# A change to a kernel

A Trainium2 kernel in raw Bass. Each change is traced through the code before it is run; then its result is given, and at the end why.

## The inputs

From the reference program:

~~~python
D_MODEL = 1024
BATCH = 1
SEQ = 512
DEPTH = 4
N_MIXERS = 3
EPS = 1e-6
N_GLA = (DEPTH + 2) // 3
N_SGU = (DEPTH + 1) // 3
N_FOX = DEPTH // 3
GLA_HEADS = 4
GLA_DK = D_MODEL // (2 * GLA_HEADS)
GLA_DV = D_MODEL // GLA_HEADS
GLA_KD = GLA_HEADS * GLA_DK
GLA_VD = GLA_HEADS * GLA_DV
GLA_RANK = 16
GLA_NORMALIZER = 16.0
GLA_CHUNK = 64
GLA_IN = 2 * GLA_KD + 2 * GLA_VD + GLA_RANK
SGU_WIDTH = D_MODEL
SGU_GROUPS = 4
SGU_GDIM = SGU_WIDTH // SGU_GROUPS
SGU_CHUNK = 128
SGU_IN = 3 * SGU_WIDTH
FOX_HEADS = 16
FOX_DH = 64
FOX_AD = FOX_HEADS * FOX_DH
FOX_BLOCK = 128
FOX_IN = 4 * FOX_AD + FOX_HEADS
FORGET_BIAS_INIT = 2.0
DEPTH_2 = 2
N_MIXERS_2 = 2
NEG_INF = -1e30
MIX_WIDTH = D_MODEL
TOK_WIDTH = 3 * MIX_WIDTH // 4
MEM_WIDTH = MIX_WIDTH // 4
DILATED_GROUPS = ((128, 1), (512, 4), (2048, 16))
ATT_HEAD_DIM = 64
ATT_HEADS = TOK_WIDTH // ATT_HEAD_DIM
HEADS_PER_GROUP = ATT_HEADS // len(DILATED_GROUPS)
BAND_BLOCK = 64
REL_BUCKETS = 32
REL_MAX_DIST = 1024
def setup_inputs(seed=0):
    out = dict(first_inputs(seed))
    for name, value in second_inputs(seed + 1).items():
        if name != "x":
            out[name + "_2"] = value
    return out
def setup_inputs(seed=0):
    import zlib
    import numpy as np
    out = dict(_drawn_inputs(seed))
    spreads = {}
    factors = {'fox_b_f': 75.176, 'dn_out_norm_2': 19.72, 'fox_g_q': 3.718, 'fox_g_k': 3.915}
    for name, (base, spread) in spreads.items():
        noise = np.random.default_rng([zlib.crc32(name.encode()), seed]).standard_normal(out[name].shape)
        drawn = base * np.exp(spread * noise) if base else spread * noise
        out[name] = jnp.asarray(drawn.astype(out[name].dtype))
    for name, factor in factors.items():
        out[name] = (out[name] * factor).astype(out[name].dtype)
    return out
~~~

## The kernel

This version passes the check below. Parts that the changes do not touch are left out, as marked.

~~~python
import itertools
from contextlib import ExitStack
import concourse.bass as bass
from concourse import mybir
F32 = mybir.dt.float32
F32R = mybir.dt.float32r
I8 = mybir.dt.int8
BF16 = mybir.dt.bfloat16
ALU = mybir.AluOpType
ACT = mybir.ActivationFunctionType
AX = mybir.AxisListType.X
P = 128
S = 512
TT = S // P
D = 1024
KT = D // P
# ... lines 17 to 24 left out
LEVELS = [1, 2, 4, 8, 16, 32, 64]
SG, SGD = 4, 256
FH, FD = 16, 64
AH, AHG = 12, 4
# ... lines 29 to 31 left out
MH, MD, ML = 4, 64, 256
NH = 6
# ... lines 34 to 41 left out
def program(nc, io, out):
    ctx = ExitStack()
    with ctx:
# ... lines 45 to 50 left out
        PS = ctx.enter_context(nc.psum_tensor("PS", [P, 8, 512], F32))
        x = sb("x", [P, TT, D])
        with nc.sbuf_tensor("hT_a", [P, KT, S], F32) as hT_a, nc.sbuf_tensor("hT_b", [P, KT, S], F32) as hT_b:
            pass
        hT_hi = sb("hT_hi", [P, KT, S], F32R)
        hT_lo = sb("hT_lo", [P, KT, S], F32R)
        with nc.sbuf_tensor("w_raw", [P, NS, CK, BW], F32) as w_raw:
# ... lines 58 to 71 left out
        with nc.sbuf_tensor("tmp_r", [P, 2, BW], F32R) as tmp_r, nc.sbuf_tensor("ajunk_r", [P, BW], F32R) as ajunk_r:
# ... lines 73 to 89 left out
        def then_dve(ins):
            own["dve"] += 1
            ins.then_inc(dve_own, 1)
            nc.vector.wait_ge(dve_own, own["dve"])
# ... lines 94 to 159 left out
        def dve_feed(upto):
            for n in range(fed.dve, min(upto + 1, len(chunks))):
                m = width(n)
                nc.vector.wait_ge(w_hidone, n + 1)
                nc.vector.tensor_tensor(w_lo[:, n % NS, :, 0:m], w_raw[:, n % NS, :, 0:m],
                                        w_hi[:, n % NS, :, 0:m].bitcast(F32), ALU.subtract).then_inc(w_lodone, 1)
# ... lines 166 to 182 left out
        def pe_block(b, forms, a_hi, a_lo, act_ready=None):
# ... lines 184 to 212 left out
        def small_dve(n, m):
# ... lines 214 to 217 left out
            nc.vector.tensor_tensor(small_lo[:, :, 0:m], small_raw[:, :, 0:m],
                                    small_hi[:, :, 0:m].bitcast(F32), ALU.subtract).then_inc(small.split, 1)
        def small_project(n, m, bank=1):
# ... lines 221 to 441 left out
                                               in1=by4(vcol("pre", KT * s)), op0=ALU.add, op1=ALU.mult).then_inc(modc_done, 1)
        operand_split = sem("operand_split")
        trans = sig("trans", "out sd sdx xn tr ev sp")
# ... lines 445 to 450 stand in the diff
        def pre_act_rows(q, xw, src, nt):
            for t in range(nt):
                nc.scalar.wait_ge(*xw(t))
# ... lines 454 to 469 left out
        def pre_dve_cols(q, a_hi, a_lo, nt):
            for k in range(KT):
                nc.vector.wait_ge(q.pre.hf, q.kb + k + 1)
                then_dve(nc.vector.tensor_copy(a_hi[:, k, :], hf[:, k % 2, 0:nt * P]))
                nc.vector.tensor_tensor(a_lo[:, k, :], hf[:, k % 2, 0:nt * P], a_hi[:, k, :].bitcast(F32),
                                        ALU.subtract).then_inc(q.pre.split, 1)
# ... lines 476 to 483 left out
        def trans_pe(cur, nxt, L):
# ... lines 485 to 492 left out
            def out_half(t, h):
                for e, (n, c) in enumerate(cur.ob.win[h]):
                    if t == 0:
                        t_.wait_ge(w_lodone, n + 1)
                        if cur.out_ready:
                            t_.wait_ge(*cur.out_ready(c))
# ... lines 499 to 508 left out
            if cur:
                early = cur.ob.body[0:4 if cur.mid else 2]
                ready, late = (z.before for z in sorted(cur.ob.half, key=lambda z: z.before.ev))
                for e, (n, h, c) in enumerate(cur.ob.body):
                    t_.wait_ge(w_lodone, n + 1)
                    if cur.out_ready:
                        t_.wait_ge(*cur.out_ready(c))
                    if e == 0:
                        t_.wait_ge(ps_evac, ready.ev)
                    if e >= len(early):
                        for t in range(TT):
# ... lines 520 to 526 stand in the diff
                        if cur.mid:
                            cur.mid()
                    if e == len(early) - 1:
                        if cur.mid:
                            if L < DEPTH:
# ... lines 532 to 539 stand in the diff
                    for h in range(2):
                        out_half(t, h)
                        if nxt and t >= 2 and h == 0:
# ... lines 543 to 545 left out
            if not cur:
# ... lines 547 to 592 left out
        def trans_act(cur, nxt, L):
            a = nc.scalar
            n0 = TT * L
            def squares(t):
                if t < TT - 1:
                    a.wait_ge(trans.out, (TT - 1) * (L - 1) + t + 1)
                else:
                    a.wait_ge(w_used, cur.ob.last + 1)
# ... lines 601 to 658 left out
        def trans_dve(cur, nxt, L):
            v = nc.vector
            n0 = TT * L
            def post(t):
                n = n0 - TT + t
                y = (nxt.xn if nxt else tail_junk)[:, t, :]
                if t == 0:
                    v.wait_ge(*cur.g_ready)
# ... lines 667 to 678 left out
            def split(t):
# ... lines 680 to 683 left out
                v.tensor_tensor(hT_lo[:, :, ts], th, hT_hi[:, :, ts].bitcast(F32), ALU.subtract).then_inc(trans.sp, 1)
# ... lines 685 to 714 left out
        def gla_layer(i, j):
# ... lines 716 to 764 left out
            def pe():
# ... lines 766 to 784 left out
                def finish():
                    pe_.wait_ge(q.szd, KT * (j + 1))
                    pe_mod(i + 1, (2, 3, 1))
# ... lines 788 to 937 left out
            def pool():
                p = nc.gpsimd
                pool_mod(i + 1, 28)
                for h, g in heads:
                    p.wait_ge(q.b_done, g + 1)
                    bt = b_(h).rearrange("p (t s) -> p t s", t=TT)
                    for l in range(NE):
# ... lines 945 to 953 left out
                        if l == 0:
                            p.tensor_tensor(e.rearrange("p (t s) -> p t s", t=TT),
                                            bt[:, :, P - 1:P].to_broadcast([P, TT, P]), bt, ALU.subtract).then_inc(q.e, 1)
# ... lines 957 to 962 left out
                        p.tensor_tensor(ev[:, :, 0, :], ref, bv[:, :, 0, :], ALU.subtract).then_inc(q.e, 1)
# ... lines 964 to 968 left out
            def dve():
# ... lines 970 to 1011 left out
                for h, g in heads:
                    def copy_level(l):
                        c = NE * g + l
                        v.wait_ge(*((q.pe_e, c + 1) if l else (q.dg, g + 1)))
                        mask = ident[:].bitcast(mybir.dt.int32) if l == 0 else lvl[:, l - 1, :]
# ... lines 1017 to 1072 left out
        def sgu_layer(i, j):
# ... lines 1074 to 1102 left out
            def pe():
# ... lines 1104 to 1116 left out
                def finish():
                    pe_mod(i + 1, (0, 1, 2))
# ... lines 1119 to 1143 left out
            def act():
                a = nc.scalar
                for n, b in enumerate(wb):
                    act_feed(ahead(b))
                    a.wait_ge(w_used, b.last + 1)
                    src = PS[:, bank_set(b):bank_set(b) + 4, :]
                    if b in (V0, V1):
                        a.activation(r.v[:, :, n * BW:(n + 1) * BW], src, ACT.Gelu_apprx_tanh).then_inc(ps_evac, 1)
                    elif b in (U0, U1):
                        f = 0 if b is U0 else 4
                        a.activation(r.usT[:, f:f + 4, :], src, ACT.Gelu_apprx_tanh).then_inc(ps_evac, 1)
                    else:
                        if b is Z1:
                            a.wait_ge(q.us, 1)
                        a.activation(r.zt[:], src, ACT.Silu).then_inc(ps_evac, 1)
                    if b is V1:
                        a.wait_ge(q.st_done, 1)
                        a.activation(r.rs[:], r.mv[:, :, 1], ACT.Sqrt).then_inc(q.lsd, 1)
            def pool():
                def mask():
# ... lines 1164 to 1236 left out
        su = sig("su", "sc ttr ex scl pt pts pv po")
        fox_s = sig("fox", "cols lz f1 F_done flat FR0 FR1 FR2 FR3 cm cmb bones")
        def norm_heads(base, n_tiles, per, bank, banks, sums, sq, tile, gain, rows_at, spread):
            nr = per * n_tiles
            W = P // per
            rr, rhi, rlo = (z[0:nr] for z in rows_at)
            def pe():
                t_ = nc.tensor
                for n in range(n_tiles):
                    t_.wait_ge(lens.sq, base.sq + n + 1)
                    t_.matmul(PS[0:nr, bank, :], sums[:, nr - per * n:2 * nr - per * n], sq(n), start=n == 0,
                              stop=n == n_tiles - 1).then_inc(lens.sum, 1)
                t_.wait_ge(lens.rows, base.rows + 1)
                for n in range(n_tiles):
                    if n >= 2:
                        t_.wait_ge(lens.nrm, base.nrm + n - 1)
                    t_.matmul(PS[:, banks[n % 2], :], spread(n), rhi, start=True, stop=False)
                    t_.matmul(PS[:, banks[n % 2], :], spread(n), rlo, start=False, stop=True).then_inc(lens.sum, 1)
            def act(src):
                for n in range(n_tiles):
                    if n >= 2:
                        nc.scalar.wait_ge(lens.sum, base.sum + n - 1)
                    nc.scalar.activation(sq(n), src(n), ACT.Square, scale=float(W) ** -0.5 if per == 2 else 1.0).then_inc(lens.sq, 1)
                nc.scalar.wait_ge(lens.sum, base.sum + n_tiles)
                nc.scalar.activation(rr, PS[0:nr, bank, :], ACT.Sqrt, bias=eps[0:nr]).then_inc(lens.root, 1)
            def dve():
                v = nc.vector
                v.wait_ge(lens.root, base.root + 1)
                then_dve(v.reciprocal(rr, rr))
                then_dve(v.tensor_copy(rhi, rr))
                v.tensor_tensor(rlo, rr, rhi.bitcast(F32), ALU.subtract).then_inc(lens.rows, 1)
                for n in range(n_tiles):
                    v.wait_ge(lens.sum, base.sum + n_tiles + n + 1)
                    v.scalar_tensor_tensor(out=tile(n), in0=tile(n), scalar=gain(n), in1=PS[:, banks[n % 2], :],
                                           op0=ALU.mult, op1=ALU.mult).then_inc(lens.nrm, 1)
            return Group(pe=pe, act=act, dve=dve)
        def fox_layer(i, j):
# ... lines 1274 to 1280 left out
            r = region(f"fox{j}", qT=([P, KT, S],), kT=([P, KT, S],), v=([P, TT, D],), szT=([P, KT, S],),
                       FR=([P, 4, S],), cm=([P, P],),
                       mask=([P, P], BF16), unit=([P, P], BF16), sums=([P, 4 * FH],), gains=([P, 8],),
# ... lines 1284 to 1289 left out
            sq = [r.szT[:, n, :] for n in range(4, 8)] + [Pb[:, 0, :], Pb[:, 1, :], PT[:, 1, :], root]
# ... lines 1291 to 1328 left out
            def pe():
# ... lines 1330 to 1370 left out
                def finish():
                    pe_mod(i + 1, (0, 1, 2))
# ... lines 1373 to 1548 left out
        def softmax_units(units, u0, s0, p0, buf):
# ... lines 1550 to 1553 left out
            def pe(gate, late=None, between=None):
# ... lines 1555 to 1559 left out
                def turn(w):
                    t_.wait_ge(*((su.scl, w.norm_n) if w.norm else (su.ex, w.u + 1)))
                    if w.u >= 2:
                        t_.wait_ge(su.pts, w.u - 1)
                    for k in range(w.n // P):
                        mm = t_.transpose(PS[:, 3 + w.u % 2, k * P:(k + 1) * P], Pb[:, w.u % 3, k * P:(k + 1) * P], ident[:])
                    mm.then_inc(su.pt, 1)
                def values(w):
                    t_.wait_ge(su.pts, w.u + 1)
                    if w.first and w.pair >= 2:
                        t_.wait_ge(su.po, w.pair - 1)
# ... lines 1571 to 1574 left out
                    mm.then_inc(su.pv, 1)
# ... lines 1576 to 1591 left out
            def act(out_view, between=None):
                a = nc.scalar
                def evac(w):
                    a.wait_ge(su.pt, w.u + 1)
                    if w.u >= 2:
                        a.wait_ge(su.pv, w.u - 1)
                    a.activation(PT[:, w.u % 2, 0:w.n], PS[:, 3 + w.u % 2, 0:w.n], ACT.Copy).then_inc(su.pts, 1)
                def take(w):
                    a.wait_ge(su.pv, w.u + 1)
                    dst, src = out_view(w, PS[:, 5 + w.pair % 2, :])
                    a.activation(dst, src, ACT.Copy).then_inc(su.po, 1)
                for u, w in enumerate(units):
                    a.wait_ge(su.ttr, w.u + 1)
                    p = Pb[:, w.u % 3, 0:w.n]
                    a.activation(p, p, ACT.Exp, scale=-1.0, bias=w.nm, accum_out=w.den).then_inc(su.ex, 1)
                    if u >= 1:
                        evac(units[u - 1])
                    if u >= 2 and units[u - 2].last:
                        take(units[u - 2])
                    if between:
                        between(u)
                evac(units[-1])
                if units[-2].last:
                    take(units[-2])
                take(units[-1])
            def dve(between=None):
                v = nc.vector
                def scale(w):
                    if not w.norm:
                        return
                    v.wait_ge(su.ex, w.u + 1)
                    then_dve(v.reciprocal(w.rd, w.den))
                    p = Pb[:, w.u % 3, 0:w.n]
                    v.tensor_scalar(p, p, w.rd, None, ALU.mult).then_inc(su.scl, 1)
                for u, w in enumerate(units):
                    v.wait_ge(su.sc, w.u + 1)
                    if w.u >= 3:
                        v.wait_ge(su.pt, w.u - 2)
                    v.tensor_tensor_reduce(out=Pb[:, w.u % 3, 0:w.n], in0=PS[:, w.u % 3, 0:w.n], in1=w.bias, scale=-1.0,
                                           scalar=-NEG, op0=ALU.add, op1=ALU.min, accum_out=w.nm).then_inc(su.ttr, 1)
                    if u >= 1:
                        scale(units[u - 1])
                    if between:
                        between(u)
                scale(units[-1])
# ... lines 1637 to 1651 left out
        def att_layer(l):
# ... lines 1653 to 1656 left out
            r = region("att", qk=([P, 12, S],), v=([P, TT, 3 * AHG * 64],), qm=([P, 2, S],), mk=([P, 2, ML],),
                       mv=([P, 2, ML],), B0=([P, AHG, 3 * P],), B1=([P, AHG, P],), B2=([P, AHG, P],), zero=([P, ML],),
                       oT=([P, KT, S],), P=([P, 3, 3 * P],), PT=([P, 2, 3 * P],), nd=([P, 2, AH, TT],), W=([P, TT, AH],), own=([P, TT],),
# ... lines 1660 to 1689 left out
            for pair in range(AH // 2):
                for t, e in itertools.product(range(TT), range(2)):
# ... lines 1692 to 1694 left out
                    if g == 0:
# ... lines 1696 to 1698 left out
                        tiles = range(lo, hi)
                    else:
                        k = ORDER[g](r.qk[rows, 6 + h // 2, :], t)
                        bias = (r.B1, r.B2)[g - 1][:, hh, :]
                        tiles = (t,)
# ... lines 1704 to 1735 left out
            def pe():
# ... lines 1737 to 1782 left out
                def natural_order():
                    for t in range(TT):
                        mm = t_.matmul(PS[:, 7, 64 * t:64 * t + 64], hf[:, 1, t * P:(t + 1) * P], r.nd[:, :, AHG:AH, :], start=True, stop=True)
                    mm.then_inc(q.rt, 1)
# ... lines 1787 to 1796 left out
                def between(u):
                    if u in FILL_AT:
                        fill(*FILL_AT[u])
                    if u == 17:
                        t_.wait_ge(*fill_taken(3))
                    if u == NU - 2:
                        t_.wait_ge(*fill_taken(5))
                    if u == NU - 1:
                        t_.wait_ge(*fill_taken(6))
                    if u == NU + 1:
                        t_.wait_ge(*fill_taken(7))
                        natural_order()
                    if u >= NU + 6 and u % 2 == 0:
                        weight_rows((u - NU - 6) // 2)
                t_.wait_ge(q.ready, 2)
                soft.pe([(ps_evac, qk2.ev), (q.toe, 16 * AH)], (ps_evac, v0.ev), between)
                t_.wait_ge(su.po, AH // 2 + 2)
                t_.wait_ge(q.wb, AH // 2)
            def act():
# ... lines 1816 to 1854 left out
                def between(u):
                    if u in TAKE_AT:
                        fill_take(TAKE_AT[u])
                    if u in FEED_AT:
                        act_feed(FEED_AT[u])
                    if u == NU + 3:
                        a.wait_ge(q.e1, 1)
                        a.activation(r.Ex, r.Ex, ACT.Exp, scale=-1.0).then_inc(q.e2, 1)
# ... lines 1863 to 1870 left out
            def dve():
# ... lines 1872 to 1881 left out
                def lowest():
                    v.wait_ge(q.rt, 1)
# ... lines 1884 to 1906 left out
                def gate(n):
                    v.wait_ge(q.wrow, n + 1)
                    v.wait_ge(su.po, n + 1)
                    v.tensor_tensor(hf[:, n % 2, :], PS[:, 7, :], r.oT[:, n, :], ALU.mult).then_inc(q.wb, 1)
                    v.wait_ge(q.wb, n + 1)
                    then_dve(v.tensor_copy(hT_hi[:, n, :], hf[:, n % 2, :]))
                    v.tensor_tensor(hT_lo[:, n, :], hf[:, n % 2, :], hT_hi[:, n, :].bitcast(F32), ALU.subtract).then_inc(q.os, 1)
                def between(u):
                    if u - 1 in FEED_AT:
                        dve_feed(FEED_AT[u - 1])
                    if u == NU + 3:
                        lowest()
                    if u == NU + 4:
                        weights()
                        v.wait_ge(w_used, qm.last + 1)
                    if u >= NU + 8 and u % 2 == 0:
                        gate((u - NU - 8) // 2)
# ... lines 1924 to 1926 left out
                for n in (6, 7):
                    v.wait_ge(su.po, n + 1)
                    then_dve(v.tensor_copy(hT_hi[:, n, :], r.oT[:, n, :]))
                    v.tensor_tensor(hT_lo[:, n, :], r.oT[:, n, :], hT_hi[:, n, :].bitcast(F32), ALU.subtract).then_inc(q.os, 1)
            return Group(q=q, load=load, pe=pe, act=act, pool=pool, dve=dve)
        ffn_s = sig("ffn", "sg hid")
        def ffn_layer(l, m):
# ... lines 1934 to 1949 left out
            def pe():
                for b in wb[1:]:
                    pe_block(b, T_forms(b), hT_hi, hT_lo)
            def act():
                a = nc.scalar
                for n, b in enumerate(wb):
                    act_feed(ahead(b))
                    a.wait_ge(w_used, b.last + 1)
                    if n:
                        a.wait_ge(ps_evac, wb[n - 1].ev)
                    dst, src = evac_pair(b, 0, 2, r.sg[:])
                    a.activation(dst, src, ACT.Silu).then_inc(q.sg, 1)
            def pool():
                pool_gain(l, io["norm_ffn_post_2"][m:m + 1])
            def dve():
                v = nc.vector
                for n, b in enumerate(wb):
                    dve_feed(ahead(b))
                    v.wait_ge(q.sg, NB * m + n + 1)
                    if m + n:
                        v.wait_ge(q.hid, NB * m + n)
                    dst, src = evac_pair(b, 2, 4, hf)
                    v.tensor_tensor(dst, evac_pair(b, 0, 2, r.sg[:])[0], src, ALU.mult).then_inc(ps_evac, 1)
                    v.wait_ge(ps_evac, b.ev)
                    hi = r.hi[:, 2 * n:2 * n + 2, :]
                    then_dve(v.tensor_copy(hi, hf[:]))
                    v.tensor_tensor(r.lo[:, 2 * n:2 * n + 2, :], hf[:], hi.bitcast(F32), ALU.subtract).then_inc(q.hid, 1)
# ... lines 1977 to 1987 left out
        def dn_layer(l):
            q = sig("dn", "conv gdve gact gcol mask prep eg D Dx nt at "
                    "vte qg ti head root ve rm free")
            UN = FH * TT + AH * TT + 2 * MH * TT
            B = Group(xm=UN, pc=UN, xe=UN, te=UN, tm=UN, ym=UN, ve=0, sd=FH * TT + 2 * MH * TT,
# ... lines 1993 to 2004 left out
            HP = NH
            NL = len(LEVELS)
            r, f_, m_, d_ = overlays(
                "dn", dict(qkvT=([P, 3 * HP, S],), szT=([P, HP, S],), oT=([P, 2, S],), low=([P, TT, 24],),
                           par=([P, 2, 12],), z=([P, TT, 12],), g=([P, TT, 12],), beta=([P, TT, 12],), nbeta=([P, TT, 12],),
                           G=([P, 2, TT, NH],), nE=([P, 2, TT, NH],), L=([P, TT, 12],), eL=([P, TT, 12],),
                           kd=([P, TT, 12],), tri=([P, 2, P],), cm=([P, 2, P],), zr=([P, P], F32R), sums=([P, 64],),
                           ss=([P, TT, NH],), rk=([P, TT, NH],), bq=([P, TT, NH],)),
                dict(xn=([P, 2, D],), raw=([P, 2, D],)),
# ... lines 2014 to 2021 stand in the diff
            q.xn = region("dnx", xn=([P, TT, D],)).xn
            mem_raw, mem_n = f_.raw[:], f_.xn[:]
            tile = lambda n: r.qkvT[:, HP * (n % 2) + n // 2, :]
            as_tile = lambda z: z.rearrange("p a m -> p (a m)")
            sq = [m_.squares[:, n, :] for n in range(4)] + [r.oT[:, n, :] for n in range(2)] + [hf[:, n, :] for n in range(2)] + \
# ... lines 2027 to 2032 left out
            wb = [add_block(w, [(0, 5 * BW, BW)], halves=True)] + project(w, [BW * c for c in range(5)]) + \
                 [add_block(w, [(0, 3096, 256)])]
            kv = add_block(io["mem_w_kv_2"][1], [(0, 0, BW)])
# ... lines 2036 to 2042 stand in the diff
            mem = softmax_units(mu, FH * TT + AH * TT + MH * TT, FH * TT + MH * TT, 8, Group(P=m_.P, PT=m_.PT, st=None))
            def load():
                small_load(3, g_small, 24)
                for n in range(wb[0].first, ob.first + NS):
                    sp_chunk(n)
                nc.sync.wait_ge(q.grows, 2)
                nc.sync.dma_start(gather[:, :], rows48).then_inc(q.gflat, 16)
                nc.sync.wait_ge(q.gflat, 32)
                for n in range(NH):
# ... lines 2052 to 2061 left out
            def mixed(a, lv, c, n=1):
# ... lines 2063 to 2065 left out
                return bass.AP(at.tensor, at.offset, [list(at.ap[0])] + chunk + [[2 * s, P // (2 * s)], [S + s, 2], [1, s]])
            def nth(h, lv, g):
                return 2 * ((NL - 1) * h + lv - 1) + g + 1
            def moved(h, lv, g):
                return 2 * (NL - 2) * h + 2 * (lv - 1) + g + 1
# ... lines 2071 to 2077 stand in the diff
                TTh, Tm, NT = d_.TT[:, h % 2], Tms[h % 2], NTs[h % 2]
                if hop < 2:
                    if lv == 1:
                        t_.wait_ge(q.pc, joined(h, 0))
                    else:
                        t_.wait_ge(q.pm, B.pm + moved(h, lv - 1, g))
                    for c in (2 * g, 2 * g + 1):
                        mm = t_.matmul(PS[:, g, P * (c % 2):P * (c % 2) + P], NT[:, cs(c)], mixed(Tm, lv, c), start=True, stop=True)
# ... lines 2086 to 2091 stand in the diff
                        for c in (2 * g, 2 * g + 1):
                            mm = t_.matmul(PS[:, 2 + g, P * (c % 2):P * (c % 2) + P], Lg(c), Xg(c), start=True, stop=True)
                    else:
                        t_.wait_ge(q.pc, joined(h, lv - 1, g))
# ... lines 2096 to 2101 left out
            def products_pe(n, m):
                t_ = nc.tensor
                if m == 0 and n >= 3:
                    t_.wait_ge(q.free, n - 2)
                for c in range(TT):
                    mm = t_.matmul(PS[:, (7, 4)[m], cs(c)], r.qkvT[:, HP + n, cs(c)], r.qkvT[:, (HP + n, n)[m], cs(c)], start=True, stop=True)
                mm.then_inc(q.prep, 1)
# ... lines 2109 to 2115 left out
            def turn_pe(k):
                t_ = nc.tensor
                t_.wait_ge(q.root, 4 * k + 4)
                if k < NH - 2:
                    t_.wait_ge(q.te, B.te + k + 3)
                for c in range(TT):
                    mm = t_.transpose(PS[:, 7, cs(c)], d_.sq[:, cs(c)], ident[:])
                mm.then_inc(q.head, 1)
# ... lines 2124 to 2129 left out
            def recur_pe(h, c, hop):
                t_ = nc.tensor
                for d in range(2):
# ... lines 2133 to 2135 left out
                    if hop == 0:
# ... lines 2137 to 2142 left out
                        if c:
                            t_.wait_ge(q.sd, B.sd + j + 1)
                            t_.matmul(PS[:, 4 + d, 0:P], r.qkvT[:, HP + h, cc], d_.S[:, d, :], start=True, stop=True).then_inc(q.rm, 1)
                            qg = r.qkvT[:, h, cc] if d == 0 else d_.qg[:, h % 2, cc]
                            t_.matmul(PS[:, 6, cc], qg, d_.S[:, d, :], start=False, stop=False)
                    elif hop == 1:
                        if c:
                            t_.wait_ge(q.rr, B.rr + j + 1)
                        elif d == 0:
                            t_.wait_ge(q.pc, joined(h, NL - 1, 1))
                            t_.wait_ge(q.at, 2 * h + 2)
                            t_.wait_ge(q.kte, B.kte + h + 1)
                        rhs = d_.r[:, d, :] if c else d_.v[:, h % 2, cc]
                        t_.matmul(PS[:, 4 + d, P:2 * P], d_.TT[:, h % 2, 1 - d, cc], rhs, start=True, stop=True).then_inc(q.vm, 1)
                    else:
                        t_.wait_ge(q.ve, B.ve + i + 1)
                        if c < TT - 1:
                            kd = r.qkvT[:, 2 * HP + h, cc] if d == 0 else d_.ks[:, h % 2, cc]
                            t_.matmul(PS[:, 4 + d, 2 * P:3 * P], kd, d_.vn[:, d, :], start=True, stop=True).then_inc(q.sm, 1)
# ... lines 2162 to 2164 left out
            def pe():
# ... lines 2166 to 2183 left out
                t_.wait_ge(q.mask, 1)
                t_.wait_ge(lens.sq, L0 + 2 * NH)
                for n in range(2 * NH):
                    z, m = 32 * (n % 4), n // 4
                    t_.matmul(PS[z:z + 32, 3, :], r.sums[:, 32 - m:64 - m], sq[n], start=m == 0, stop=m == 2).then_inc(lens.sum, 1)
# ... lines 2189 to 2201 left out
                for c in range(TT):
                    mm = t_.transpose(PS[:, 2, cs(c)], sq[0][:, cs(c)], ident[:])
# ... lines 2204 to 2206 left out
                t_.wait_ge(q.gdve, 3)
                t_.wait_ge(q.mask, 4)
                for d in range(2):
                    t_.matmul(PS[:, 7, 24 * d:24 * d + 24], r.tri[:, d, :], r.g[:, :, NH * d:NH * d + NH], start=True, stop=True)
# ... lines 2211 to 2221 stand in the diff
                for h in range(NH + 1):
                    n = h + 1
                    for lv in range(1, NL):
                        for hop in range(4):
                            if h < NH:
# ... lines 2227 to 2229 left out
                            if h >= 2 and lv == 1 and hop == 1:
                                turn_pe(h - 2)
                            if n < NH:
                                if lv == 4 and hop == 2:
                                    products_pe(n, 0)
                                if lv == 5 and hop == 1:
                                    products_pe(n, 1)
                                    rows_pe(n, 0)
                                if lv == 6 and hop == 1:
# ... lines 2239 to 2247 stand in the diff
                a = nc.scalar
                for n, b in zip(kinds, wb):
                    if n == 6:
                        a.wait_ge(lens.sum, 2 * L0 + 2 * NH)
                        a.activation(sq[0], PS[:, 3, :], ACT.Copy).then_inc(lens.rows, 1)
# ... lines 2253 to 2271 left out
                    if n == 2:
                        a.wait_ge(ps_evac, b.ev)
                        a.wait_ge(mem_x.split, 2 * KT)
                        for m in range(2 * NH):
                            a.activation(sq[m], tile(m), ACT.Square).then_inc(lens.sq, 1)
                a.wait_ge(q.gdve, 2)
# ... lines 2278 to 2288 left out
                a.wait_ge(q.gdve, 4)
                a.activation(r.ss[:], r.ss[:], ACT.Sqrt)
                a.wait_ge(q.gdve, 5)
                a.activation(r.eL[:], r.L[:], ACT.Exp)
                a.activation(r.nE[:], r.G[:], ACT.Exp)
# ... lines 2294 to 2301 stand in the diff
                    if n:
# ... lines 2303 to 2308 stand in the diff
                        ins = a.activation(d_.v[:, n % 2, cs(c)], PS[:, 5, cs(c)], ACT.Identity, scale=r.ss[:, c, n:n + 1])
                    ins.then_inc(q.vte, 1)
                def upright_act(n):
                    a.wait_ge(q.tm, B.tm + n + 1)
                    a.wait_ge(q.at, 2 * n + 1)
                    a.activation(Ms[n % 2], PS[:, 7, :], ACT.Copy).then_inc(q.te, 1)
                def keys_act(n):
                    a.wait_ge(q.prep, 4 * n + 4)
                    for d in range(2):
                        kd = (r.qkvT[:, 2 * HP + n, :], d_.ks[:, n % 2, :])[d]
                        for c in range(TT):
                            ins = a.activation(kd[:, cs(c)], PS[:, 5, cs(c)], ACT.Identity,
                                               scale=r.kd[:, c, NH * d + n:NH * d + n + 1])
                    ins.then_inc(q.kte, 1)
                def recur_act(k, step):
                    for d in range(2):
                        c = step if d == 0 else TT - 1 - step
# ... lines 2326 to 2333 stand in the diff
                for h in range(NH + 1):
                    n = h + 1
                    for lv in range(1, NL):
                        if h < NH:
                            for g in range(2):
                                if lv < NL - 1:
                                    a.wait_ge(q.pc, joined(h, lv - 1, g))
                                    a.activation(Lm[:, g, :], mixed(d_.TT[:, h % 2], lv, 2 * g, 2), ACT.Copy)
                                a.wait_ge(q.xm, B.xm + nth(h, lv, g))
# ... lines 2343 to 2353 left out
                        if h and lv == 5:
                            a.wait_ge(q.root, 4 * h - 2)
                            a.activation(d_.rt[:], d_.rt[:], ACT.Sqrt).then_inc(q.root, 1)
                        if h and lv == TT:
                            a.wait_ge(q.head, 2 * h - 1)
                            if h > 1:
                                a.wait_ge(q.os, B.os + h - 1)
# ... lines 2361 to 2364 left out
            def pool():
# ... lines 2366 to 2374 left out
                p.memset(m_.mst[:], 0.0).then_inc(q.mask, 1)
# ... lines 2376 to 2378 left out
                ins.then_inc(q.mask, 1)
                for d, sgn in ((0, 1), (1, -1)):
# ... lines 2381 to 2384 left out
                    p.affine_select(out=r.cm[:, d, :], in_=r.cm[:, d, :], compare_op=ALU.is_ge, fill=NEG, base=0,
                                    pattern=[[sgn, P]], channel_multiplier=-sgn).then_inc(q.mask, 1)
                p.wait_ge(su.po, 10)
                for n in range(NH):
                    if n >= 2:
                        p.wait_ge(q.xm, B.xm + nth(n - 2, NL - 1, 1))
# ... lines 2391 to 2401 left out
                    p.tensor_tensor(d_.qg[:, n % 2, :], d_.eb[:], r.qkvT[:, n, :], ALU.mult).then_inc(q.qg, 1)
# ... lines 2403 to 2405 left out
            def dve():
# ... lines 2407 to 2409 left out
                for n, b in zip(kinds, wb):
# ... lines 2411 to 2421 left out
                    tiles = 4 if n < 4 else 2
                    for tap in (2, 0, 1, 3, 4):
                        o = tap - CONV // 2
                        lo, hi = max(0, -o), S - max(0, o)
                        for j in range(tiles):
# ... lines 2427 to 2432 left out
                            else:
                                v.wait_ge(q.conv, step - tiles + 1)
# ... lines 2435 to 2442 left out
                for d in range(2):
                    v.tensor_tensor(r.z[:, :, NH * d:NH * d + NH], r.low[:, :, 12 * d:12 * d + NH],
                                    r.par[:, 1:2, NH * d:NH * d + NH].to_broadcast([P, TT, NH]), ALU.add).then_inc(q.gdve, 1)
# ... lines 2446 to 2448 left out
                v.scalar_tensor_tensor(out=r.g[:], in0=r.g[:], scalar=-1.0, in1=r.par[:, 0:1, :].to_broadcast([P, TT, 12]),
                                       op0=ALU.mult, op1=ALU.mult).then_inc(q.gdve, 1)
# ... lines 2451 to 2457 left out
                for d in range(2):
                    ins = v.tensor_tensor(r.beta[:, :, NH * d:NH * d + NH], r.beta[:, :, NH * d:NH * d + NH], r.rk[:], ALU.mult)
                then_dve(ins)
                v.tensor_scalar(r.nbeta[:], r.beta[:], -1.0, None, ALU.mult).then_inc(q.gdve, 1)
                v.wait_ge(q.gcol, 1)
                v.tensor_copy(r.G[:].rearrange("p d t h -> p (d t h)"), PS[:, 7, 0:48])
                then_dve(v.tensor_copy(r.L[:].rearrange("p t h -> p (t h)"), PS[:, 7, 48:96]))
                for d in range(2):
                    ins = v.tensor_tensor(r.kd[:, :, NH * d:NH * d + NH], r.L[:, :, NH * d:NH * d + NH], r.G[:, d, :, :], ALU.subtract)
# ... lines 2467 to 2474 stand in the diff
                    for c in range(TT):
                        ins = v.scalar_tensor_tensor(out=decay(n, d)[:, cs(c)], in0=gr(n, d)[:, cs(c)],
                                                     scalar=r.G[:, d, c, n:n + 1], in1=r.cm[:, d, :],
                                                     op0=ALU.subtract, op1=ALU.add)
                    ins.then_inc(q.D, 1)
                def weigh_dve(n, d):
                    W = NTs[n % 2]
                    v.wait_ge(q.Dx, 2 * n + d + 1)
                    for c in range(TT):
                        if d == 0:
                            ins = v.tensor_scalar(W[:, cs(c)], decay(n, 0)[:, cs(c)], r.nbeta[:, c, n:n + 1], None, ALU.mult)
                        else:
                            ins = v.scalar_tensor_tensor(out=W[:, cs(c)], in0=decay(n, 1)[:, cs(c)],
                                                         scalar=r.nbeta[:, c, NH + n:NH + n + 1], in1=W[:, cs(c)],
                                                         op0=ALU.mult, op1=ALU.add)
                    then_dve(ins)
# ... lines 2491 to 2496 stand in the diff
                        v.tensor_tensor(d_.AT[:, n % 2, d, :], decay(n, d), PS[:, 4, :], ALU.mult).then_inc(q.at, 1)
                def neighbours_dve(n, side):
                    mask = lvl[:, 0, :].rearrange("p (b h) -> p b h", h=2).unsqueeze(1).to_broadcast([P, TT, P // 2, 2])
                    if side == 0:
                        v.wait_ge(q.ti, 2 * n + 2)
                        v.wait_ge(q.nt, n + 1)
                        into, off = d_.TT[:, n % 2], NTs[n % 2]
                    else:
                        v.wait_ge(q.te, B.te + n + 1)
                        into, off = Tms[n % 2], Ms[n % 2]
                    for e in range(2):
                        rows = into[:, e, :].rearrange("p (c b h) -> p c b h", c=TT, h=2)[:, :, :, e]
                        ins = v.copy_predicated(rows, mask[:, :, :, e], off.rearrange("p (c b h) -> p c b h", c=TT, h=2)[:, :, :, e])
                    if side:
                        ins.then_inc(q.pc, 1)
                def level_dve(h, lv):
                    s = LEVELS[lv]
                    mask = lvl[:, lv, :].rearrange("p (b h s) -> p b h s", h=2, s=s).unsqueeze(1).to_broadcast([P, 2, P // (2 * s), 2, s])
                    for g in range(2):
                        v.wait_ge(q.ym, B.ym + nth(h, lv, g))
                        new = [PS[:, 2 + g, m:m + 256].rearrange("p (c b h s) -> p c b h s", c=2, h=2, s=s) for m in (0, 256)]
                        if lv < NL - 1:
                            v.copy_predicated(mixed(Tms[h % 2], lv, 2 * g, 2), mask, new[0]).then_inc(q.pm, 1)
                        v.copy_predicated(mixed(d_.TT[:, h % 2], lv, 2 * g, 2), mask, new[1]).then_inc(q.pc, 1)
                def residual_dve(k, step):
                    for d in range(2):
                        c = step if d == 0 else TT - 1 - step
                        v.wait_ge(q.rm, B.rm + ((TT - 1) * k + step - 1) * 2 + d + 1)
                        v.scalar_tensor_tensor(out=d_.r[:, d, :], in0=PS[:, 4 + d, 0:P], scalar=r.nE[:, d, c, k:k + 1],
                                               in1=d_.v[:, k % 2, cs(c)], op0=ALU.mult, op1=ALU.add).then_inc(q.rr, 1)
                def state_dve(k, step):
                    for d in range(2):
                        c = step if d == 0 else TT - 1 - step
                        j = ((TT - 1) * k + step) * 2 + d
                        v.wait_ge(q.sm, B.sm + j + 1)
                        new = PS[:, 4 + d, 2 * P:3 * P]
                        if step == 0:
                            v.tensor_copy(d_.S[:, d, :], new).then_inc(q.sd, 1)
                        else:
                            v.wait_ge(q.sd, B.sd + j - 1)
# ... lines 2537 to 2539 left out
                def gate_dve(k, part):
                    gated = r.szT[:, k, :]
                    if part == 0:
                        v.wait_ge(q.root, 4 * k + 1)
                        v.tensor_tensor(d_.rt[:], d_.rt[:], r.bq[:, :, k], ALU.add).then_inc(q.root, 1)
                    elif part == 1:
                        v.wait_ge(q.root, 4 * k + 3)
                        then_dve(v.reciprocal(d_.rt[:], d_.rt[:]))
                        by_chunk = lambda a: a.rearrange("p (c s) -> p c s", c=TT)
                        v.tensor_tensor(by_chunk(d_.sq[:]), by_chunk(PS[:, 6, :]), d_.rt[:].unsqueeze(2).to_broadcast([P, TT, P]),
# ... lines 2550 to 2552 left out
                        v.scalar_tensor_tensor(out=gated, in0=PS[:, 7, :], scalar=conv_cols[:, NCONV - 1:NCONV],
                                               in1=gated, op0=ALU.mult, op1=ALU.mult).then_inc(q.free, 1)
                    else:
# ... lines 2556 to 2567 stand in the diff
                for h in range(NH + 1):
                    n, k = h + 1, h - 1
                    for lv in range(1, NL):
# ... lines 2571 to 2574 left out
                        if n < NH:
                            if lv == 2 or lv == 3:
                                decay_dve(n, lv - 2)
                            if lv == 4 or lv == 5:
                                weigh_dve(n, lv - 4)
                            if lv == 5:
# ... lines 2581 to 2604 stand in the diff
                 lambda: dn_layer(6), lambda: ffn_layer(7, 1)]
        layers = []
        for n, layer in enumerate(LAYER):
# ... lines 2608 to 2685 left out
~~~

## The check

Each version is built for the chip and then run in the instruction-level simulator with its race detector on. The run must end, and the outputs must be finite and agree with the reference within bounds. A version can fail by a data race, a semaphore race, a deadlock, NaN or inf, wrong values, a read of memory that it has not written, or a refusal by the build. The simulator fills memory that was never written with NaN and refuses most reads of bytes that still belong to an earlier tile.

## Change 1, to the kernel above

~~~diff
--- before.py
+++ after.py
@@ -445,6 +445,7 @@
         def norm_front(q, m):
             sides.n, sides.last = 0, [None, None]
             q.i, q.st, q.mid, q.mod_bank = m, stat, None, 2 if m in (0, 3) else 0
+            q.tiles, q.rest = ((2, 3), (0, 1)), None
             q.region_free = (trans.tr, TT * (m + 1))
         def wide(k):
             return PS[:, k, 0:2 * P]
@@ -520,7 +521,7 @@
                             mm = out_pass(n, h, c, t)
                         mm.then_inc(w_used, 1)
                     else:
-                        for t in (2, 3):
+                        for t in cur.tiles[0]:
                             out_pass(n, h, c, t)
                     if e == 1:
                         t_.wait_ge(ps_evac, late.ev)
@@ -532,8 +533,10 @@
                                 pe_mod_turn(L, cur.mod_bank)
                                 t_.wait_ge(modc_done, L + 1)
                             t_.wait_ge(*cur.g_ready)
+                        if cur.rest:
+                            t_.wait_ge(*cur.rest)
                         for n, h, c in early:
-                            for t in (0, 1):
+                            for t in cur.tiles[1]:
                                 mm = out_pass(n, h, c, t)
                             mm.then_inc(w_used, 1)
                 for t in range(TT):
@@ -2014,8 +2017,8 @@
                 dict(hi=([P, KT, ML], F32R), lo=([P, KT, ML], F32R), qm=([P, 2, S],), mk=([P, 2, ML],), mv=([P, 2, ML],), zero=([P, ML],), P=([P, 3, ML],),
                      PT=([P, 2, ML],), mst=([P, 4, 4],), squares=([P, 4, S],)),
                 dict(v=([P, 2, S],), TT=([P, 2, 2, S],), AT=([P, 2, 2, S],), qg=([P, 2, S],), ks=([P, 2, S],),
-                     W=([P, S],), eb=([P, S],), S=([P, 2, P],), r=([P, 2, P],), vn=([P, 2, P],), sq=([P, S],), rt=([P, TT],)))
-            NTs, Ms = (d_.W[:], hT_a[:, 5, :]), (hT_b[:, 4, :], hT_b[:, 5, :])
+                     W=([P, S],), S=([P, 2, P],), r=([P, 2, P],), vn=([P, 2, P],), eb=([P, S],), sq=([P, S],), rt=([P, TT],)))
+            NTs, Ms = (hT_a[:, 5, :], d_.W[:]), (hT_b[:, 4, :], hT_b[:, 5, :])
             Tms = (hT_a[:, 6:8, :], hf)
             X, Lm = hT_b[:, 6:8, 0:2 * P], hT_b[:, 6:8, 2 * P:4 * P]
             decay = lambda n, d: hT_a[:, 4, :] if d else Ms[n % 2]
@@ -2036,7 +2039,8 @@
             ob = add_out(io["dn_w_out_2"][0])
             q.ins, q.ob, q.halves, q.tok = wb, ob, True, None
             q.modulated, q.scale, q.bias = None, vcol("mix_pre", KT), None
-            q.a_hi, q.a_lo, q.out_ready = hT_hi, hT_lo, None
+            q.a_hi, q.a_lo, q.out_ready = hT_hi, hT_lo, lambda c: (q.os, B.os + (2, 4, KT, KT)[c])
+            q.tiles, q.rest = ((0, 1), (2, 3)), (q.os, B.os + KT)
             q.grow, q.g_ready = grow.row, (grow.landed, 16 * (l - DEPTH + 1))
             g_small = w.rearrange("(k p) n -> p k n", p=P)[:, :, 3072:3096]
             mu = memory_units(m_)
@@ -2071,7 +2075,9 @@
             def left(h, lv, g):
                 return 2 * (NL - 2) * h + 2 * (lv - 1) + g + 1
             def joined(h, lv, g=0):
-                return B.pc + (2 * NL - 1) * h + (2 * lv + g if lv else 1)
+                if lv == 0:
+                    return B.pc + (2 * NL - 1) * h + (-1 if h else 1)
+                return B.pc + (2 * NL - 1) * h + 2 * lv + g + (lv == NL - 1 and h < NH - 1)
             def invert_pe(h, lv, hop):
                 t_ = nc.tensor
                 g = hop % 2
@@ -2086,6 +2092,8 @@
                     mm.then_inc(q.xm, 1)
                 else:
                     t_.wait_ge(q.xe, B.xe + nth(h, lv, g))
+                    if h and lv == 1:
+                        t_.wait_ge(q.pc, joined(h - 1, NL - 1, g))
                     Xg = lambda c: X[:, g, P * (c % 2):P * (c % 2) + P]
                     if lv < NL - 1:
                         Lg = lambda c: Lm[:, g, P * (c % 2):P * (c % 2) + P]
@@ -2211,11 +2219,13 @@
                 t_.matmul(PS[:, 7, 48:96], ones[:], r.g[:], start=True, stop=True).then_inc(q.gcol, 1)
                 t_.wait_ge(q.gdve, 5)
                 t_.transpose(PS[0:48, 7, P:2 * P], r.G[:].rearrange("p d t h -> p (d t h)"), ident[:]).then_inc(q.gturn, 1)
-                mem.pe([(q.mask, 4), (q.gdve, 4)])
+                def between(u):
+                    if u == 4:
+                        t_.wait_ge(q.grows, 2)
+                        products_pe(0, 0)
+                mem.pe([(q.mask, 4), (q.gdve, 4)], None, between)
                 t_.wait_ge(su.po, 10)
-                t_.wait_ge(q.grows, 2)
-                for m in range(2):
-                    products_pe(0, m)
+                products_pe(0, 1)
                 rows_pe(0, 0)
                 upright_pe(0)
                 rows_pe(0, 1)
@@ -2239,9 +2249,9 @@
                                     rows_pe(n, 1)
                         if n < NH and lv == 5:
                             upright_pe(n)
-                    if h == NH:
-                        turn_pe(h - 1)
-                t_.wait_ge(q.os, B.os + KT)
+                def finish():
+                    turn_pe(NH - 1)
+                q.mid = finish
             def conv_done(n):
                 return 20 * (n + 1) if n < 4 else 90
             def act():
@@ -2294,8 +2304,6 @@
                 a.activation(r.kd[:], r.kd[:], ACT.Exp).then_inc(q.gact, 1)
                 a.wait_ge(q.gturn, 2)
                 a.activation(rows48, PS[0:48, 7, P:2 * P], ACT.Copy).then_inc(q.grows, 1)
-                mem.act(lambda w, src: (r.oT[:, w.local_pair, :], src))
-                a.wait_ge(su.po, 10)
                 def decay_act(n, d):
                     a.wait_ge(q.gr[n % 2], landed(n))
                     a.wait_ge(q.D, 2 * n + d + 1)
@@ -2303,6 +2311,8 @@
                         a.wait_ge(q.qg, 2 * n)
                     a.activation(d_.eb[:] if d else ajunk[:], gr(n, d), ACT.Exp).then_inc(q.eg, 1)
                     a.activation(decay(n, d), decay(n, d), ACT.Exp).then_inc(q.Dx, 1)
+                mem.act(lambda w, src: (r.oT[:, w.local_pair, :], src), lambda u: decay_act(0, u - 12) if u in (12, 13) else None)
+                a.wait_ge(su.po, 10)
                 def values_act(n):
                     a.wait_ge(q.prep, 4 * n + 3)
                     for c in range(TT):
@@ -2326,8 +2336,6 @@
                         a.wait_ge(q.vm, B.vm + (TT * k + step) * 2 + d + 1)
                         a.activation(d_.vn[:, d, :], PS[:, 4 + d, P:2 * P], ACT.Identity,
                                      scale=r.beta[:, c, NH * d + k:NH * d + k + 1]).then_inc(q.ve, 1)
-                for d in range(2):
-                    decay_act(0, d)
                 values_act(0)
                 upright_act(0)
                 keys_act(0)
@@ -2467,8 +2475,6 @@
                 ins.then_inc(q.gdve, 1)
                 v.wait_ge(q.gact, 2)
                 v.tensor_scalar(r.nE[:], r.nE[:], -1.0, None, ALU.mult).then_inc(q.gdve, 1)
-                mem.dve()
-                v.wait_ge(su.po, 10)
                 v.wait_ge(q.gdve, 6)
                 def decay_dve(n, d):
                     v.wait_ge(q.gr[n % 2], landed(n))
@@ -2491,6 +2497,15 @@
                 def keys_dve(n):
                     v.wait_ge(q.prep, 4 * n + 1)
                     v.tensor_tensor(NTs[n % 2], NTs[n % 2], PS[:, 7, :], ALU.mult).then_inc(q.nt, 1)
+                def between(u):
+                    if u in (10, 11):
+                        decay_dve(0, u - 10)
+                    if u in (13, 14):
+                        weigh_dve(0, u - 13)
+                    if u == 14:
+                        keys_dve(0)
+                mem.dve(between)
+                v.wait_ge(su.po, 10)
                 def queries_dve(n):
                     v.wait_ge(q.prep, 4 * n + 2)
                     for d in range(2):
@@ -2556,12 +2571,8 @@
                         v.wait_ge(q.free, k + 1)
                         then_dve(v.tensor_copy(hT_hi[:, k, :], gated))
                         v.tensor_tensor(hT_lo[:, k, :], gated, hT_hi[:, k, :].bitcast(F32), ALU.subtract).then_inc(q.os, 1)
-                        v.wait_ge(q.os, B.os + k + 1)
-                for d in range(2):
-                    decay_dve(0, d)
-                for d in range(2):
-                    weigh_dve(0, d)
-                keys_dve(0)
+                        if k < NH - 1:
+                            v.wait_ge(q.os, B.os + k + 1)
                 queries_dve(0)
                 for side in range(2):
                     neighbours_dve(0, side)
@@ -2581,24 +2592,23 @@
                                 keys_dve(n)
                             if lv == 6:
                                 neighbours_dve(n, 0)
+                                neighbours_dve(n, 1)
                         if h < NH:
                             level_dve(h, lv)
                         if h and lv < TT:
                             state_dve(k, lv - 1)
+                        if h == NH and 3 <= lv <= TT:
+                            then_dve(v.tensor_copy(hT_hi[:, 3 + lv, :], r.oT[:, lv - 3, :]))
+                            v.tensor_tensor(hT_lo[:, 3 + lv, :], r.oT[:, lv - 3, :], hT_hi[:, 3 + lv, :].bitcast(F32),
+                                            ALU.subtract).then_inc(q.os, 1)
                         if h and lv == 5:
                             gate_dve(k, 0)
-                        if n < NH:
-                            if lv == 5:
-                                queries_dve(n)
-                            if lv == 6:
-                                neighbours_dve(n, 1)
+                        if n < NH and lv == 5:
+                            queries_dve(n)
                         if h and lv == 6:
                             gate_dve(k, 1)
                 for part in (2, 3):
                     gate_dve(NH - 1, part)
-                for n in range(2):
-                    then_dve(v.tensor_copy(hT_hi[:, 6 + n, :], r.oT[:, n, :]))
-                    v.tensor_tensor(hT_lo[:, 6 + n, :], r.oT[:, n, :], hT_hi[:, 6 + n, :].bitcast(F32), ALU.subtract).then_inc(q.os, 1)
             return Group(q=q, load=load, pe=pe, act=act, pool=pool, dve=dve)
         LAYER = [lambda: gla_layer(0, 0), lambda: sgu_layer(1, 0), lambda: fox_layer(2, 0),
                  lambda: gla_layer(3, 1), lambda: att_layer(4), lambda: ffn_layer(5, 0),
~~~

### Trace

1. Hunks in the diff's order.
 - `norm_front`: new `q.tiles`, `q.rest`.
 - `trans_pe`: tile order comes from `cur.tiles`; new optional wait `cur.rest`.
 - dn overlay: `eb` moves behind `vn`; `NTs` entries swap.
 - dn fields: `out_ready` on `q.os`, `tiles`, `rest`.
 - `joined`: new `q.pc` numbers.
 - `invert_pe`: extra `q.pc` wait at level 1, hops 2 and 3.
 - PE around `mem.pe`: `products_pe(0, 0)` at u 4 (bank 7).
 - PE tail: `turn_pe(5)` becomes `q.mid`; the wait for `B.os + KT` goes.
 - ACT: `decay_act(0, d)` inside `mem.act` at u 12, 13.
 - DVE: decay, weigh, keys of head 0 inside `mem.dve`; `neighbours_dve(n, 1)` before `level_dve(h, 6)`; `oT` copies at h 6, lv 3 and 4; the `q.os` wait of the last gate dropped.

2. `q.tiles`: could `norm_front` overwrite dn's own values? It resets `sides.n, sides.last`, bookkeeping that fits a call ahead of a layer's regions; dn assigns `tiles` after its overlays. The call line is left out.

3. `joined`, with NL = 7, so 13 increments per head. Order on DVE: neighbours 0 gives 1; levels 1 to 5 of head 0 give 2 to 11; neighbours 1 gives 12; level 6 gives 13 and 14. Formula: `joined(0,0)` = 1, `joined(0,1,0)` = 2, `joined(0,5,1)` = 11, `joined(1,0)` = 13-1 = 12, `joined(0,6,0)` = 12+1 = 13, `joined(0,6,1)` = 14. Middle: head 2 starts at 26-1 = 25; head 1's level 5 ended at 13+11 = 24, so 25 matches. Last: head 5, level 6 gives 65+12 = 77 and 78, with no neighbour added because `h < NH - 1` is false. All agree.

4. `joined(h, 0)` no longer implies that level 6 of the previous head left banks 2 and 3. Does PE overwrite them too early? Level 1, hops 0 and 1 write banks 0 and 1, whose ACT readers PE already awaited through `q.xe`. Hops 2 and 3 write bank `2 + g`; the added `joined(h - 1, NL - 1, g)` waits for 13 or 14, the very copies reading that bank. Closed by that line.

5. `Lm` and `X` under the weaker wait: ACT rewrites `Lm` at level 1 after count 12. DVE reached 12 only after waiting `q.ym` of level 5, the last level using `Lm`. ACT rewrites `X` after `q.xm` of the new head, which PE raises after its level-6 reads; the Trainium skill's TensorE page states that matmuls start and complete in program order. Both are safe.

6. Can the earlier `neighbours_dve(n, 1)` deadlock? It waits `q.te`, raised by `upright_act(n)`, which needs `q.at` from `queries_dve(n)` at lv 5, earlier on DVE, and `q.tm` from `upright_pe(n)` at PE's lv 5. PE's level 6 in `invert_pe` needs only level-5 copies and `q.xe` up to its last hop. The printed ACT level-6 lines need `q.xm`. No cycle is visible; ACT's call line is left out.

7. Overlay bytes per partition. `m_`: hi 0, lo 8192, qm 16384, mk 20480, mv 22528, zero 24576, P 25600, PT 28672, mst 30720, squares 30784 to 38976. New `d_`: v 0, TT 4096, AT 12288, qg 20480, ks 24576, W 28672, S 30720, r 31744, vn 32768, eb 33792 to 35840, then sq. The total is unchanged. Is `eb`, written by ACT during the memory attention, over live bytes? It covers parts of squares 1 and 2 only, consumed by the `lens.sum` matmuls ahead of `mem.pe`; it misses P, PT and mst.

8. `W` overlaps live `m_.PT`. After the swap head 0 uses `hT_a[:, 5, :]`; `W` belongs to head 1, first written by `weigh_dve(1, 0)` at h 0, lv 4, after `v.wait_ge(su.po, 10)`. The swap closes this. Head 0's other outputs are `hT_b[:, 4, :]` and `hT_a[:, 4, :]`, outside `m_`.

9. Could those rows still feed projections? DVE at u 10 has waited `su.sc`, raised by PE scores issued after the projections. `r.cm` is complete too, since the `mem.pe` gate waits `q.mask` 4.

10. Bank 7 at PE u 4: memory attention uses banks 0 to 2, 3 and 4, 5 and 6. The earlier ACT reader of bank 7 raises `q.grows`, waited for right before the product; DVE's reads of `G` and `L` precede `gdve` 5. Bank 7 is free.

11. Waits inside the attention: DVE u 13 finishes `scale(12)`, then waits `Dx` 1. ACT u 12 does exp 12, evac 11, perhaps take 10, then `decay_act(0, 0)`, whose `D` 1 came at DVE u 10. Evac 11 needs turn 11 and older values; turn 11 needs `scl` of unit 11, done at DVE u 12. Scores 14 need the reduction of unit 11, also done. `keys_dve(0)` at u 14 needs `prep` 1 from PE u 4. No cycle. The gather rows `landed(0)` depend on `q.grows`, raised before `mem.act`; the remaining load lines are left out.

12. `oT` copies: `hT_hi` and `hT_lo` take the places of the closed `hT_a` and `hT_b`. Rows 6 and 7 of the first are `Tms[0]`, last used by head 4. Rows 6 and 7 of the second are `X` and `Lm`; at h 6 DVE has already waited `q.ym` for (5, 6, both g), so PE finished reading. ACT rewrites neither at h 6, by `if h < NH`.

13. `q.os` counts: gates 0 to 4, two `oT` rows, gate 5, in all 8. `out_ready` asks 2, 4, 8, 8. Values 2 and 4 mean rows 0,1 and 0 to 3 as long as gates 0 to 3 precede the copies; the printed ACT wait for `h - 1` gates fits that. Dropping the wait for k = 5 is needed, as its count is 8.

14. `trans_pe` with dn: early is four chunks. e 0 and 1 run tiles 0 and 1, then `cur.mid()` runs `turn_pe(5)`, then e 2, 3, then `rest` waits 8, then tiles 2 and 3. Is there a cycle? Gate 5 parts 2 and 3 need `q.head` from mid, which precedes `rest`. The first two `out_ready` waits must not ask for 8; the `body` ordering is left out, but one half per step at chunk 0 fits `ready` and `late`.

15. Banks of early tiles: tiles 0 and 1 are likely banks 0, 1, 2, 3. PE's last recurrence waits `q.ve`, so ACT left 4 and 5; banks 0 and 1 ended at `q.xe`, banks 2 and 3 at the `q.pc` wait for `joined(h, NL - 1, 1)` in `recur_pe`. Banks 6 and 7, still read by gate 5, belong to tiles 2 and 3 behind `rest`. The bank map is left out, though the tile swap matches it.

16. One exposure: PE now needs `w_lodone` for the first two output chunks before `turn_pe(5)`. A DVE feed placed only after gate 5 would hang. `load` brings the chunks to `ob.first + NS` in before the gather, so early feeding is possible; the feed lines are left out.

17. Weighing: no printed fault. The riskiest new access is the early output pass before gate 5, closed by `q.rest` and the bank split; the rewritten `q.pc` numbering is exact. What remains is hidden feed and bank lines, with a hang the likeliest alternative. The forecast is a pass.

Verdict before the run: it passes the check (chance of passing: 75 in 100).

### Result

The version passed the check.

## Why change 1 passed

A near version failed with a data race:

~~~text
PsumBankConflict: PSUM bank conflict (core 0): PE WRITE(PS) and the earlier DVE READ(PS) both use PSUM bank 2, partitions 0-31, and nothing orders them: the earlier instruction is DVE instruction #1915 and engine PE is only synchronized with DVE instructions through #1914.
Prior Instruction I-22163 : DVE CopyPredicated wait:S[su_pv]>=155 out=[dt.float32@dn_TT_set:[[2048, 128], [128, 2], [576, 2], [1, 64]]] in=[dt.int8@lvl_set+768:[[1792, 128], [0, 2], [1, 128]], dt.float32@PS_set+1280:[[4096, 128], [1, 256]]]  update:S[su_ttr]++1
[cut]
~~~

From that version to this one:

~~~diff
--- before.py
+++ after.py
@@ -2093,4 +2093,6 @@
                 else:
                     t_.wait_ge(q.xe, B.xe + nth(h, lv, g))
+                    if h and lv == 1:
+                        t_.wait_ge(q.pc, joined(h - 1, NL - 1, g))
                     Xg = lambda c: X[:, g, P * (c % 2):P * (c % 2) + P]
                     if lv < NL - 1:
~~~

The easiest break is PSUM bank 2 as one head hands over to the next. `neighbours_dve(n, 1)` now runs before `level_dve(h, 6)`, so `joined(1, 0)` is only 12 above `B.pc`. Head 0's level-6 copies bring counts 13 and 14, so head 1's level-1 start no longer implies that they ended.

Hops 2 and 3 then write `PS[:, 2 + g, ...]`, the banks those copies read. The added `t_.wait_ge(q.pc, joined(h - 1, NL - 1, g))` asks for 13 (g 0) or 14 (g 1), the copy reading that bank.

The near version lacks only that wait. Its message names DVE #1915, a `CopyPredicated` with mask `lvl_set+768` (6 x 128, so level 6) reading `PS_set+1280` (1024 + 256, bank 2, g 0). Its wait for 155 equals `B.ym` 144 plus 11, so head 0. PE was synchronized through #1914, likely the neighbour copy of count 12. The PE write is not printed in full; likely it is head 1's level-1 product.

The rule is the message's: two engines on one bank and one 32-partition quadrant of it (here bank 2, partitions 0-31) need an order. The Trainium skill's PSUM page says such a collision raises an error rather than stalling. The near version on a chip: not run.

The trace in hindsight. The forecast was right. Steps 3 and 4 decided it: the recounted `q.pc` numbers (1, 2 to 11, 12, 13 and 14; last 77 and 78) and the added wait for banks 2 and 3, whose absence the near run turns into the race. One reason is false, at the end of step 13: dropping the wait for k = 5 was not needed. Kept, it would ask for `B.os + 6`, which gates 0 to 4 and the two `oT` rows already exceed with 7, so it would pass without waiting for gate 5's increment, the eighth. The other steps' conclusions hold.

Steps 2, 6, 11, 14, 15 and 16 rested partly on left-out lines (calls, loads, the `body` order, the bank map, the feeds), and step 7 on the left-out overlay helper. The pass settles in the simulator that these doubts produce no failure: the early feeds of step 16 do not hang, and the early tiles of step 15 do not conflict. It does not show those lines.

To carry over. When a semaphore increment is moved ahead of others on the same engine, recount every wait on it, and check which PSUM reads an old wait covered only because they came before that increment.
